# A change to a kernel

A Trainium2 kernel in raw Bass. Each change is traced through the code before it is run; then its result is given, and at the end why.

## The inputs

From the reference program:

~~~python
D_MODEL = 1024
BATCH = 1
SEQ = 1024
DEPTH = 1
DEC_BATCH = 8
DEC_SEQ = 4
PAST_LEN = 8192
PAGE_SIZE = 128
MIX_WIDTH = D_MODEL
POOL_WIDTH = MIX_WIDTH // 2
CONV_WIDTH = MIX_WIDTH - POOL_WIDTH
POOL_WINDOWS = (2, 4, 8, 16)
N_POOL_GROUPS = len(POOL_WINDOWS)
POOL_GROUP = POOL_WIDTH // N_POOL_GROUPS
POOL_STATE = max(POOL_WINDOWS) - 1
CONV_KERNEL = 31
CONV_STATE = CONV_KERNEL - 1
N_IN = POOL_WIDTH + 2 * CONV_WIDTH
PEER_HEADS = 8
PEER_KEY_DIM = 256
PEER_HALF = PEER_KEY_DIM // 2
N_KEYS = 128
N_EXPERTS = N_KEYS * N_KEYS
PEER_TOPK = 16
PEER_BLOCK = 128
N_MOD = 6
EPS = 1e-6
kernel_name = 'hybrid_pool_conformer_peer_adaln_step'
_drawn_inputs = setup_inputs
def setup_inputs(seed: int = 0) -> dict:
    key = jax.random.key(seed)
    ks = jax.random.split(key, 24)
    f32 = jnp.float32
    nrm = lambda k, shp, s: (jax.random.normal(k, shp, f32) * s).astype(f32)
    D = D_MODEL
    return {
        'x_prompt': nrm(ks[0], (BATCH, SEQ, D), 1.0),
        'x_sample': nrm(ks[1], (DEC_BATCH, DEC_SEQ, D), 1.0),
        'state_pool': nrm(ks[2], (DEPTH, DEC_BATCH, POOL_STATE, POOL_WIDTH), 1.0),
        'state_conv': nrm(ks[3], (DEPTH, DEC_BATCH, CONV_STATE, CONV_WIDTH), 0.5),
        'c_prompt': nrm(ks[4], (BATCH, D), 1.0),
        'c_sample': nrm(ks[5], (DEC_BATCH, D), 1.0),
        'w_ada': nrm(ks[6], (DEPTH, D, N_MOD * D), 0.5 * D ** -0.5),
        'b_ada': nrm(ks[7], (DEPTH, N_MOD * D), 0.02),
        'g_norm1': 1.0 + nrm(ks[8], (DEPTH, D), 0.05),
        'g_norm2': 1.0 + nrm(ks[9], (DEPTH, D), 0.05),
        'w_in': nrm(ks[10], (DEPTH, D, N_IN), D ** -0.5),
        'b_in': nrm(ks[11], (DEPTH, N_IN), 0.02),
        'w_pool': nrm(ks[12], (DEPTH, N_POOL_GROUPS, POOL_GROUP, POOL_GROUP), POOL_GROUP ** -0.5),
        'pool_scale': 1.0 + nrm(ks[13], (DEPTH, POOL_WIDTH), 0.1),
        'conv_w': nrm(ks[14], (DEPTH, CONV_KERNEL, 1, CONV_WIDTH), CONV_KERNEL ** -0.5),
        'conv_b': nrm(ks[15], (DEPTH, CONV_WIDTH), 0.02),
        'ln_g': 1.0 + nrm(ks[16], (DEPTH, CONV_WIDTH), 0.05),
        'ln_b': nrm(ks[17], (DEPTH, CONV_WIDTH), 0.02),
        'w_out': nrm(ks[18], (DEPTH, MIX_WIDTH, D), MIX_WIDTH ** -0.5),
        'b_out': nrm(ks[19], (DEPTH, D), 0.02),
        'w_query': nrm(ks[20], (DEPTH, D, PEER_HEADS * PEER_KEY_DIM), D ** -0.5),
        'sub_keys': nrm(ks[21], (DEPTH, PEER_HEADS, 2, N_KEYS, PEER_HALF), PEER_HALF ** -0.5),
        'u_table': nrm(ks[22], (DEPTH, N_EXPERTS, D), D ** -0.5),
        'v_table': nrm(ks[23], (DEPTH, N_EXPERTS, D), PEER_HEADS ** -0.5),
        'g_final': 1.0 + nrm(jax.random.fold_in(key, 99), (D,), 0.05),
    }
def setup_inputs(seed=0):
    import zlib
    import numpy as np
    out = dict(_drawn_inputs(seed))
    spreads = {}
    factors = {'g_norm2': 4.178,
     'b_in': 2.816,
     'pool_scale': 2.735,
     'conv_b': 8.0,
     'ln_g': 6.482,
     'ln_b': 21.447,
     'b_out': 6.887}
    for name, (base, spread) in spreads.items():
        noise = np.random.default_rng([zlib.crc32(name.encode()), seed]).standard_normal(out[name].shape)
        drawn = base * np.exp(spread * noise) if base else spread * noise
        out[name] = __import__('jax').numpy.asarray(drawn.astype(out[name].dtype))
    for name, factor in factors.items():
        out[name] = (out[name] * factor).astype(out[name].dtype)
    return out
~~~

## The kernel

This version passes the check below. Parts that the changes do not touch are left out, as marked.

~~~python
from contextlib import ExitStack
import concourse.bass as bass
from concourse import mybir
F32 = mybir.dt.float32
BF16 = mybir.dt.bfloat16
U32 = mybir.dt.uint32
ALU = mybir.AluOpType
ACT = mybir.ActivationFunctionType
AX = mybir.AxisListType.X
P = 128
D = 1024
KC = D // P
T = 1024
NB = T // P
NS = 8
TS = 4
S = NS * TS
NT = T + S
NR = 1 + NS
NMOD = 6
G = 4
WIN = [2, 4, 8, 16]
PS = 15
CK = 31
CS = CK - 1
GW = G * P
EPS = 1e-6
H = 8
K = 16
NKEY = 128
HALF = 512
CH = 4
RING = 2 * CH
CPH = K // CH
SH1, SC1, GT1, SH2, SC2, GT2 = range(NMOD)
REG = [(0, HALF), (HALF, HALF), (T, S)]
PARTS = 4
PK = H * K // PARTS
PIECES = 6
def build(nc, x_prompt, x_sample, state_pool, state_conv, c_prompt, c_sample, w_ada, b_ada, g_norm1, g_norm2,
          w_in, b_in, w_pool, pool_scale, conv_w, conv_b, ln_g, ln_b, w_out, b_out, w_query, sub_keys,
          u_table, v_table, g_final, y_prompt, y_sample, pool_prompt, conv_prompt, pool_sample, conv_sample):
    x1_dram = nc.dram_tensor("x1_scratch", [NT, D], F32, kind="Internal").ap()
    mod_dram = nc.dram_tensor("mod_scratch", [NR, NMOD * D], F32, kind="Internal").ap()
    with ExitStack() as ctx:
# ... lines 46 to 57 stand in the diff
        def sb(name, shape, dt=F32):
            return ctx.enter_context(nc.sbuf_tensor(name, shape, dt))
        def sem(name):
            return ctx.enter_context(nc.semaphore(name))
        wbuf = sb("wbuf", [P, 3 * KC * HALF])
        ada = wbuf[:, :].rearrange("p (r k n) -> p r k n", r=3, k=KC)
# ... lines 64 to 69 stand in the diff
        flat = h1t[:, :, :].rearrange("p k t -> p (k t)")
        csil = flat[0:NR, 0:D]
        sq = flat[:, 0:G * NT].rearrange("p (c t) -> p c t", c=G)
        st_out = flat[0:S, G * NT:G * NT + 4 * GW].rearrange("p (s n) -> p s n", s=4)
        mixt = sb("mixt", [P, 2 * G, NT])
        mflat = mixt[:, :, :].rearrange("p k t -> p (k t)")
# ... lines 76 to 104 stand in the diff
        rstd = sb("rstd", [P, NB + 1])
        c_in, par_in, g_in, wp_in, bout_in = (sem(n) for n in ("c_in", "par_in", "g_in", "wp_in", "bout_in"))
        ada_in = [sem(f"ada_in{i}") for i in range(3)]
        x_in = [sem(f"x_in{i}") for i in range(3)]
        w_in_in, w_out_in, gt1_in = sem("w_in_in"), sem("w_out_in"), sem("gt1_in")
        const_ready, csil_ready, ct_ps, ct_ready = sem("const_ready"), sem("csil_ready"), sem("ct_ps"), sem("ct_ready")
        par_ps, par_ready = sem("par_ps"), sem("par_ready")
        mod_ps, mod_taken, modrow_ready, modt_ps, modt_ready = (
            sem(n) for n in ("mod_ps", "mod_taken", "modrow_ready", "modt_ps", "modt_ready"))
        mod_stored = sem("mod_stored")
        ss_ready, std_ready, xn_ready, xt_ps, h1_ready = (
            sem(n) for n in ("ss_ready", "std_ready", "xn_ready", "xt_ps", "h1_ready"))
        proj_ps, act_taken, glu_done = sem("proj_ps"), sem("act_taken"), sem("glu_done")
        diff_ready, pool_ps, pool_ready = sem("diff_ready"), sem("pool_ps"), sem("pool_ready")
        new_ready = sem("new_ready")
# ... lines 120 to 126 stand in the diff
            return P if i < NB else S
        def x_rows(i):
            return x_prompt[0, i * P:(i + 1) * P, :] if i < NB else x_sample.rearrange("b t d -> (b t) d")
        @block.sync
        def _(sp):
            sp.dma_start(csil[0:1, :], c_prompt).then_inc(c_in, 16)
            sp.dma_start(csil[1:NR, :], c_sample).then_inc(c_in, 16)
            w_ada_v = w_ada[0].rearrange("(k p) n -> p k n", p=P)
            for n in range(12):
                if n == 1:
                    for row, n_rows, src in ((0, 12, b_in), (12, 4, conv_b), (16, 4, ln_g), (20, 4, ln_b), (24, 4, pool_scale)):
                        sp.dma_start(prow[row:row + n_rows, :], src[0].rearrange("(c p) -> c p", p=P)).then_inc(par_in, 16)
                    sp.dma_start(cwrow[:, :], conv_w[0, :, 0, :].rearrange("j (c p) -> (j c) p", p=P)).then_inc(par_in, 16)
                    sp.dma_start(sprow[:, :], state_pool[0].rearrange("b s n -> (b s) n")).then_inc(par_in, 16)
                    sp.dma_start(scrow[:, :, :], state_conv[0].rearrange("(h b) s n -> (b s) h n", h=2)).then_inc(par_in, 16)
# ... lines 142 to 164 stand in the diff
                sp.wait_ge(xt_ps, NB - 1 + i)
                sp.dma_start(xr[0:rows(i), i % 3], x_rows(i)).then_inc(x_in[i % 3], 16)
# ... lines 167 to 172 stand in the diff
            for b in range(NS):
                sp.dma_start(pool_sample[0, b, PS - TS:PS, :], st_out[b * TS:(b + 1) * TS, 2]).then_inc(st_stored, 16)
                sp.dma_start(conv_sample[0, b, CS - TS:CS, :], st_out[b * TS:(b + 1) * TS, 3]).then_inc(st_stored, 16)
            for i in range(NB + 1):
                sp.wait_ge(x1_ready, i + 1)
                sp.dma_start(x1_dram[i * P:i * P + rows(i), :], xr[0:rows(i), i % 3]).then_inc(x1_stored[i % 3], 16)
                if i + 3 <= NB:
                    sp.wait_ge(x1_stored[i % 3], 16 * (i // 3 + 1))
                    sp.dma_start(xr[0:rows(i + 3), i % 3], x_rows(i + 3)).then_inc(x_in[i % 3], 16)
            for i in range(3):
                sp.wait_ge(x1_stored[i], 16 * 3)
            sp.wait_ge(st_stored, 16 * (4 + 2 * NS))
        @block.gpsimd
        def _(pool):
# ... lines 187 to 194 left out
            pool.memset(zc[:, :, 0:CS], 0.0)
            for g, w in enumerate(WIN):
                for t in range(16):
                    pool.memset(inv[:, g, t:t + 1], 1.0 / min(t + 1, w))
            pool.drain().then_inc(const_ready, 1)
            pool.wait_ge(par_ready, 1)
            for g, w in enumerate(WIN):
                pool.wait_ge(act_taken, 2 * g + 2)
                src, srcs, step = zp[:, g], zps[:, g], 1
                for lvl in range(g + 1):
                    dst, dsts, lo = tree[:, lvl % 2], trees[:, lvl % 2], 2 * step - 1
                    pool.tensor_tensor(dst[:, lo:PS + T], src[:, lo:PS + T], src[:, lo - step:PS + T - step], ALU.add)
# ... lines 207 to 209 left out
                    src, srcs, step = dst, dsts, 2 * step
# ... lines 211 to 222 left out
            pool.drain().then_inc(new_ready, 1)
        @block.scalar
        def _(act):
# ... lines 226 to 243 stand in the diff
                    act.wait_ge(glu_done, c)
                for r, (t0, n) in enumerate(REG):
                    last = act.activation(scr[:, t0:t0 + n], ps[3 * (3 * c % 2) + r][:, 0:n], ACT.Sigmoid,
                                          bias=bi[:, 8 + c:9 + c])
                last.then_inc(act_taken, 1)
                act.wait_ge(proj_ps, 3 * c + 3)
                bank = 3 * ((3 * c + 2) % 2)
                for r in range(2):
                    act.activation(zp[:, c, PS + r * HALF:PS + (r + 1) * HALF], ps[bank + r][:, :], ACT.Identity,
                                   bias=bi[:, c:c + 1])
# ... lines 254 to 256 left out
            for g in range(G):
                act.wait_ge(pool_ps, g + 1)
                for r, (t0, n) in enumerate(REG):
                    last = act.activation(mixt[:, g, t0:t0 + n], ps[3 * (g % 2) + r][:, 0:n], ACT.Copy, scale=psc[:, g:g + 1])
                last.then_inc(pool_ready, 1)
            for s in range(4):
# ... lines 263 to 279 stand in the diff
            dve.tensor_copy(ct[:, :, :], ps[0][:, 0:KC * NR].rearrange("p (k r) -> p k r", k=KC)).then_inc(ct_ready, 1)
            dve.wait_ge(par_ps, 1)
            dve.tensor_copy(par[:, :], ps[1][:, 0:28])
            dve.tensor_copy(cw[:, :, :], ps[1][:, P:P + CK * G].rearrange("p (j c) -> p j c", c=G))
            for g in range(G):
                dve.tensor_copy(zps[:, g, :, 0:PS], ps[2][:, g * NS * PS:(g + 1) * NS * PS].rearrange("p (b s) -> p b s", s=PS))
                for h in range(2):
# ... lines 287 to 295 stand in the diff
                part = modrow[:, col * D:(col + 1) * D]
# ... lines 297 to 325 stand in the diff
                bank = 3 * ((3 * c + 1) % 2)
                for r in range(2):
                    dve.scalar_tensor_tensor(out=zc[:, c, CS + r * HALF:CS + (r + 1) * HALF], in0=ps[bank + r][:, :],
                                             scalar=bi[:, 4 + c:5 + c], in1=scr[:, r * HALF:(r + 1) * HALF],
                                             op0=ALU.add, op1=ALU.mult)
                dve.scalar_tensor_tensor(out=zcs[:, c, :, CS:CS + TS], in0=ps[bank + 2][:, 0:S].rearrange("p (b t) -> p b t", b=NS),
                                         scalar=bi[:, 4 + c:5 + c], in1=scr[:, T:NT].rearrange("p (b t) -> p b t", b=NS),
                                         op0=ALU.add, op1=ALU.mult)
                dve.drain().then_inc(glu_done, 1)
                out_p = mixt[:, G + c, 0:T]
                out_s = mixt[:, G + c, T:NT].rearrange("p (b t) -> p b t", b=NS)
                dve.tensor_scalar(out_p, zc[:, c, 0:T], cw[:, 0, c:c + 1], cb[:, c:c + 1], ALU.mult, ALU.add)
                dve.tensor_scalar(out_s, zcs[:, c, :, 0:TS], cw[:, 0, c:c + 1], cb[:, c:c + 1], ALU.mult, ALU.add)
                for j in range(1, CK):
                    dve.drain()
                    dve.scalar_tensor_tensor(out=out_p, in0=zc[:, c, j:j + T], scalar=cw[:, j, c:c + 1], in1=out_p,
                                             op0=ALU.mult, op1=ALU.add)
# ... lines 343 to 359 stand in the diff
                dve.wait_ge(mix_ps, i + 1)
# ... lines 361 to 367 stand in the diff
        @block.tensor
        def _(pe):
            pe.wait_ge(const_ready, 1)
# ... lines 371 to 384 left out
            for n in range(12):
                pe.wait_ge(ada_in[n % 3], 32 * (n // 3 + 1))
                if n >= 3:
                    pe.wait_ge(mod_taken, n - 2)
                bank = ps[5 + n % 3][0:NR, :]
                pe.matmul(bank, ones1[0:1, 0:NR], ada_b[0:1, n % 3], start=True, stop=False)
# ... lines 391 to 414 stand in the diff
                    if c and t == 0:
                        pe.wait_ge(glu_done, c)
                    if t == 1 and c:
# ... lines 418 to 435 left out
            for s in range(4):
                if s >= 2:
                    pe.wait_ge(st_ready, s - 1)
# ... lines 439 to 444 left out
                last.then_inc(st_ps, 1)
            pe.wait_ge(conv_done, G)
            pe.wait_ge(pool_ready, G)
# ... lines 448 to 482 stand in the diff
        krow = v_ring[:, 0:2, :].rearrange("p a (b k) -> p (a b) k", k=P)
        mod2 = sb("mod2", [P, 3, D])
        gfin = sb("gfin", [P, D])
# ... lines 486 to 490 left out
        h2t = sb("h2t", [P, KC, P])
# ... lines 492 to 515 left out
        dot = sb("dot", [P, K])
        gel = sb("gel", [P, K])
        act_w = sb("act_w", [P, K])
# ... lines 519 to 530 stand in the diff
        turns, fold_ready = sem("turns"), sem("fold_ready")
        top_ready, exp_ready, found, eid_taken, gate_taken = (
            sem(n) for n in ("top_ready", "exp_ready", "found", "eid_taken", "gate_taken"))
        acc_ready, acc_free, fin_ss, fin_std, y_ready, y_stored = (
            sem(n) for n in ("acc_ready", "acc_free", "fin_ss", "fin_std", "y_ready", "y_stored"))
        u_rows, v_rows = u_table[0], v_table[0]
        acc = ps[0:2]
        S2, A2, GT = range(3)
        LAST = NB - 1
# ... lines 540 to 560 stand in the diff
        def _(sp):
            sp.dma_start(x1[:, :], x1_dram[0:P, :]).then_inc(x1_in, 16)
# ... lines 563 to 571 stand in the diff
                sp.wait_ge(h2_ready, f)
                sp.dma_start(x1[:, :], x1_dram[bass.ds(f * P, P), :]).then_inc(x1_in, 16)
            def store(b):
# ... lines 575 to 577 left out
            def y_load(b):
                sp.dma_start(y[:, :], x1_dram[bass.ds(b * P, P), :]).then_inc(y_in, 16)
# ... lines 580 to 588 left out
            for q in range(4):
                sp.dma_start(x1[q * S:(q + 1) * S, :], x1_dram[T:NT, :]).then_inc(x1_in, 16)
# ... lines 591 to 648 left out
        def _(act):
# ... lines 650 to 654 left out
            def root(f, col, ready, done):
                act.wait_ge(ready, f + 1)
                act.activation(st[:, col + 1:col + 2], st[:, col:col + 1], ACT.Sqrt, bias=eps_c[:, :], scale=1.0 / D).then_inc(done, 1)
            def query(f, part):
                if part == 0:
                    act.wait_ge(h2_ps, f + 1)
                    for i in range(2):
                        last = act.activation(h2t[:, 4 * i:4 * i + 4, :], ps[2 + i][:, :].rearrange("p (a t) -> p a t", a=4), ACT.Copy)
                    last.then_inc(h2t_ready, 1)
                act.wait_ge(q_ps, f * PARTS + part + 1)
                act.activation(qt[:, :, :], ps[4][:, :].rearrange("p (a t) -> p a t", a=4), ACT.Copy).then_inc(qt_ready, 1)
            def softmax(f, part):
                act.wait_ge(top_ready, f * PARTS + part + 1)
                g = gaten[:, 2 * part:2 * part + 2, :]
# ... lines 669 to 675 stand in the diff
                    act.activation(act_w[:, c0 + j:c0 + j + 1], gel[:, c0 + j:c0 + j + 1], ACT.Copy,
                                   scale=gate[:, c * CH + j:c * CH + j + 1])
                act.drain()
                act.wait_ge(v_free, n + 1)
                for j in range(CH):
                    last = act.activation(diag[:, c % 2 * CH + j, :], fold[:, :], ACT.Copy, scale=act_w[:, c0 + j:c0 + j + 1])
                last.then_inc(diag_ready, 1)
            def block_steps(b, beside, chunks, is_first=False):
                for c in range(chunks):
                    if c % NCP == 0:
                        part = c // NCP
                        if chunks == NCH:
                            act.wait_ge(found, b * PARTS + part + 1)
                            act.activation(gatec[:, 2 * part:2 * part + 2, :], gaten[:, 2 * part:2 * part + 2, :], ACT.Copy)
                        else:
                            act.wait_ge(found, (b + 1) * PARTS)
# ... lines 692 to 699 left out
                    for df, part in beside["query"].get(c, []):
                        query(b + df, part)
                    for df, part in beside["soft"].get(c, []):
# ... lines 703 to 708 stand in the diff
                block_steps(b, steady, NCH)
            block_steps(LAST, steady, NCH)
            act.wait_ge(const2, 1)
# ... lines 712 to 714 left out
        def _(dve):
            dve.drain().then_inc(u_free, 2)
            dve.drain().then_inc(v_free, 2)
            dve.drain().then_inc(dot_free, CPH)
            dve.drain().then_inc(acc_free, 1)
            dve.wait_ge(const2, 1)
            def norm(f, loads):
                dve.wait_ge(x1_in, 16 * loads)
                dve.tensor_tensor_reduce(scratch[:, :], x1[:, :], x1[:, :], 1.0, 0.0, ALU.mult, ALU.add, st[:, 0:1]).then_inc(ss_done, 1)
# ... lines 724 to 728 left out
                dve.tensor_tensor(h2n[:, :], h2n[:, :], mod2[:, S2], ALU.add).then_inc(h2_ready, 1)
# ... lines 730 to 746 left out
            def key_numbers(a):
                shape = [P, 2, K, K]
# ... lines 749 to 755 left out
            def piece(f, part, i, own=False):
# ... lines 757 to 782 left out
                else:
                    key_numbers(1)
                    if not own:
                        dve.wait_ge(eid_taken, (f - 1) * PARTS + part + 1)
                    dve.scalar_tensor_tensor(out=eidn[:, part * PK:(part + 1) * PK].rearrange("p (a k) -> p a k", a=2),
                                             in0=keyno[:, 0], scalar=float(NKEY), in1=keyno[:, 1], op0=ALU.mult, op1=ALU.add)
                    dve.wait_ge(exp_ready, f * PARTS + part + 1)
# ... lines 790 to 795 left out
            def chunk(n, c, r):
                c0 = c % CPH * CH
                dve.wait_ge(dot_free, n + 1)
                for j in range(CH):
                    slot = c % 2 * CH + j
# ... lines 801 to 808 stand in the diff
                for i in range(2):
                    dve.tensor_tensor(scratch[:, i * HALF:(i + 1) * HALF], acc[i][:, :], mod2[:, GT, i * HALF:(i + 1) * HALF], ALU.mult)
                dve.drain().then_inc(acc_free, 1)
# ... lines 812 to 814 left out
                dve.tensor_tensor_reduce(scratch[:, :], y[:, :], y[:, :], 1.0, 0.0, ALU.mult, ALU.add, st[:, 3:4]).then_inc(fin_ss, 1)
# ... lines 816 to 818 left out
                dve.scalar_tensor_tensor(out=y[:, :], in0=y[:, :], scalar=st[:, 5:6], in1=gfin[:, :], op0=ALU.mult, op1=ALU.mult).then_inc(y_ready, 1)
# ... lines 820 to 845 left out
            dve.wait_ge(mod2_in, 16 * (3 + 4 * NS * 2))
# ... lines 847 to 850 left out
        def _(pe):
# ... lines 852 to 856 left out
            def query(f, part, own=False):
                if part == 0:
                    pe.wait_ge(h2_ready, f + 1)
                    for k in range(KC):
                        last = pe.transpose(ps[2 + k // 4][:, k % 4 * P:(k % 4 + 1) * P], h2n[:, k * P:(k + 1) * P], ident[:, :])
                    last.then_inc(h2_ps, 1)
                    pe.wait_ge(h2t_ready, f + 1)
                if own:
# ... lines 865 to 871 stand in the diff
                pe.wait_ge(s_taken, f * PARTS + part)
                for i in range(4):
                    last = pe.matmul(ps[5][:, i * P:(i + 1) * P], qt[:, i, :], keyt[:, part * 4 + i, :], start=True, stop=True)
                last.then_inc(s_ps, 1)
# ... lines 876 to 879 left out
            def chunk(n, c, r):
                pe.wait_ge(diag_ready, n + 1)
# ... lines 882 to 887 left out
                last.then_inc(v_free, 1)
            def block_steps(b, beside, chunks, is_first=False):
                pe.wait_ge(acc_free, b + 1)
                zero(True)
                for c in range(chunks):
                    chunk(b * NCH + c, c, b * (NCH // 2) + c // 2)
                    for df, part in beside["query"].get(c, []):
                        query(b + df, part, own=is_first and df == 0)
# ... lines 896 to 901 stand in the diff
            block_steps(LAST, steady, NCH)
            block_steps(NB, none_beside, NCP)
# ... lines 904 to 907 left out
def kernel(**inputs):
# ... lines 909 to 914 left out
    for name in _INS:
        a = _np.ascontiguousarray(inputs[name])
        arrays[f"in_{name}_dram"] = a
        args.append(nc.dram_tensor(f"in_{name}_dram", a.shape, _mybir.dt.from_np(a.dtype), kind="ExternalInput").ap())
    for i, shape in enumerate(_OUTS):
        args.append(nc.dram_tensor(f"out_{i}_dram", shape, _mybir.dt.float32, kind="ExternalOutput").ap())
# ... lines 921 to 923 left out
~~~

## The check

Each version is built for the chip and then run in the instruction-level simulator with its race detector on. The run must end, and the outputs must be finite and agree with the reference within bounds. A version can fail by a data race, a semaphore race, a deadlock, NaN or inf, wrong values, a read of memory that it has not written, or a refusal by the build. The simulator fills memory that was never written with NaN and refuses most reads of bytes that still belong to an earlier tile.

## Change 1, to the kernel above

~~~diff
--- before.py
+++ after.py
@@ -46,12 +46,14 @@
         ps = [ctx.enter_context(nc.psum_tensor(f"bank{i}", [P, HALF], F32)) for i in range(8)]
         ident = ctx.enter_context(nc.sbuf_tensor("ident", [P, P], F32))
         eps_c = ctx.enter_context(nc.sbuf_tensor("eps_c", [P, 1], F32))
-        mixer_phase(nc, ps, ident, eps_c, x1_dram, mod_dram, x_prompt, x_sample, state_pool, state_conv, c_prompt,
+        wq = ctx.enter_context(nc.sbuf_tensor("wq", [P, PARTS, KC, HALF], F32))
+        wq_in = [ctx.enter_context(nc.semaphore(f"wq_in{i}")) for i in range(PARTS)]
+        mixer_phase(nc, ps, ident, eps_c, wq, wq_in, w_query, x1_dram, mod_dram, x_prompt, x_sample, state_pool, state_conv, c_prompt,
                     c_sample, w_ada, b_ada, g_norm1, g_norm2, w_in, b_in, w_pool, pool_scale, conv_w, conv_b,
                     ln_g, ln_b, w_out, b_out, pool_prompt, conv_prompt, pool_sample, conv_sample)
-        expert_phase(nc, ps, ident, eps_c, x1_dram, mod_dram, w_query, sub_keys, u_table, v_table, g_final,
+        expert_phase(nc, ps, ident, eps_c, wq, wq_in, x1_dram, mod_dram, sub_keys, u_table, v_table, g_final,
                      y_prompt, y_sample)
-def mixer_phase(nc, ps, ident, eps_c, x1_dram, mod_dram, x_prompt, x_sample, state_pool, state_conv, c_prompt,
+def mixer_phase(nc, ps, ident, eps_c, wq, wq_in, w_query, x1_dram, mod_dram, x_prompt, x_sample, state_pool, state_conv, c_prompt,
                 c_sample, w_ada, b_ada, g_norm1, g_norm2, w_in, b_in, w_pool, pool_scale, conv_w, conv_b,
                 ln_g, ln_b, w_out, b_out, pool_prompt, conv_prompt, pool_sample, conv_sample):
     with ExitStack() as ctx:
@@ -64,6 +66,7 @@
         win = wbuf[:, :].rearrange("p (k n) -> p k n", k=KC)
         wout = wbuf[:, 0:KC * D].rearrange("p (k n) -> p k n", k=KC)
         bout = wbuf[0:1, KC * D:KC * D + D]
+        gt1 = wbuf[:, KC * D + D + NT:KC * D + 2 * D + NT]
         rstd_ln = wbuf[:, KC * D + D:KC * D + D + NT]
         ada_b = sb("ada_b", [1, 3, HALF])
         h1t = sb("h1t", [P, KC, NT])
@@ -76,29 +79,33 @@
         modrow = mflat[0:NR, 0:NMOD * D]
         g1row = mflat[0:NR, NMOD * D:(NMOD + 1) * D]
         g2row = mflat[0:NR, (NMOD + 1) * D:(NMOD + 2) * D]
+        prow = mflat[0:28, (NMOD + 2) * D:(NMOD + 2) * D + P]
+        cwrow = mflat[0:CK * G, (NMOD + 2) * D + P:(NMOD + 2) * D + 2 * P]
         xr = sb("xr", [P, 3, D])
         scr = sb("scr", [P, NT])
-        zp = sb("zp", [P, G, PS + T])
-        zps = sb("zps", [P, G, NS, PS + TS])
-        zc = sb("zc", [P, G, CS + T])
-        zcs = sb("zcs", [P, G, NS, CS + TS])
-        tree = sb("tree", [P, 2, PS + T])
-        trees = sb("trees", [P, 2, NS, PS + TS])
-        gt1 = sb("gt1", [P, D])
+        wqflat = wq[:, :, :, :].rearrange("p a k n -> p (a k n)")
+        at = 0
+        def share(*shape):
+            nonlocal at
+            n = 1
+            for x in shape:
+                n *= x
+            at += n
+            names = " ".join("abc"[:len(shape)])
+            return wqflat[:, at - n:at].rearrange(f"p ({names}) -> p {names}", **dict(zip("abc", shape)))
+        zp, zps = share(G, PS + T), share(G, NS, PS + TS)
+        zc, zcs = share(G, CS + T), share(G, NS, CS + TS)
+        tree, trees = share(2, PS + T), share(2, NS, PS + TS)
+        sprow, scrow, wp = share(GW)[0:NS * PS], share(2, GW)[0:NS * CS // 2], share(G, P)
+        new_rows = share(2, G * S).rearrange("p a (g t) -> p a g t", g=G)
+        inv = share(G, 16)
         gt1s = sb("gt1s", [S, D])
         ct = sb("ct", [P, KC, NR])
-        prow = sb("prow", [28, P])
-        cwrow = sb("cwrow", [CK * G, P])
         par = sb("par", [P, 28])
         cw = sb("cw", [P, CK, G])
         bi, cb, lg, lb, psc = par[:, 0:12], par[:, 12:16], par[:, 16:20], par[:, 20:24], par[:, 24:28]
-        sprow = sb("sprow", [NS * PS, GW])
-        scrow = sb("scrow", [NS * CS // 2, 2, GW])
         modt = sb("modt", [P, 2, KC, NR])
-        wp = sb("wp", [P, G, P])
-        inv = sb("inv", [P, G, 16])
         ones1 = sb("ones1", [1, P])
-        new_rows = sb("new_rows", [P, 2, G, S])
         mean_w = sb("mean_w", [P, P])
         ss = sb("ss", [P, NB + 1])
         std = sb("std", [P, NB + 1])
@@ -120,7 +127,9 @@
         conv_done, st_ps, st_ready, st_stored = sem("conv_done"), sem("st_ps"), sem("st_ready"), sem("st_stored")
         mean_ps, xc_ready, sq_ready, var_ps, lnstd_ready, yn_ready, cm_ready = (
             sem(n) for n in ("mean_ps", "xc_ready", "sq_ready", "var_ps", "lnstd_ready", "yn_ready", "cm_ready"))
-        mix_ps, x1_ready = sem("mix_ps"), sem("x1_ready")
+        mix_ps, x1_ready, xt_taken = sem("mix_ps"), sem("x1_ready"), sem("xt_taken")
+        XB = ((2, 3), (4, 0))
+        OB = ((6, 7), (0, 1), (2, 3))
         x1_stored = [sem(f"x1_stored{i}") for i in range(3)]
         block = ctx.enter_context(nc.Block())
         def rows(i):
@@ -142,23 +151,22 @@
                     sp.dma_start(g1row, g_norm1.broadcast_to([NR, D])).then_inc(g_in, 16)
                     sp.dma_start(g2row, g_norm2.broadcast_to([NR, D])).then_inc(g_in, 16)
                     sp.dma_start(wp[:, :, :], w_pool[0].rearrange("g c d -> c g d")).then_inc(wp_in, 16)
+                    for i in range(3):
+                        sp.dma_start(xr[0:rows(i), i % 3], x_rows(i)).then_inc(x_in[i % 3], 16)
                 if n >= 3:
                     sp.wait_ge(mod_ps, n - 2)
                 sp.dma_start(ada[:, n % 3], w_ada_v[:, :, n * HALF:(n + 1) * HALF]).then_inc(ada_in[n % 3], 16)
                 sp.dma_start(ada_b[:, n % 3], b_ada[:, n * HALF:(n + 1) * HALF]).then_inc(ada_in[n % 3], 16)
-            for i in range(3):
-                sp.dma_start(xr[0:rows(i), i % 3], x_rows(i)).then_inc(x_in[i % 3], 16)
-            sp.wait_ge(mod_ps, 12)
-            sp.dma_start(win, w_in[0].rearrange("(k p) n -> p k n", p=P)).then_inc(w_in_in, 16)
+                if 4 <= n < 10:
+                    i = n - 1
+                    sp.wait_ge(xt_ps, i - 2)
+                    sp.dma_start(xr[0:rows(i), i % 3], x_rows(i)).then_inc(x_in[i % 3], 16)
+            w_in_v = w_in[0].rearrange("(k p) n -> p k n", p=P)
+            for ready, k0, k1 in ((10, 0, 2), (11, 2, 5), (12, 5, KC)):
+                sp.wait_ge(mod_ps, ready)
+                sp.dma_start(win[:, k0:k1], w_in_v[:, k0:k1]).then_inc(w_in_in, 16)
             sp.wait_ge(modrow_ready, 1)
             sp.dma_start(mod_dram, modrow).then_inc(mod_stored, 16)
-            for i in range(3, NB + 1):
-                sp.wait_ge(xt_ps, i - 2)
-                sp.dma_start(xr[0:rows(i), i % 3], x_rows(i)).then_inc(x_in[i % 3], 16)
-            sp.wait_ge(mod_stored, 16)
-            sp.dma_start(gt1[:, :], mod_dram[0:1, GT1 * D:(GT1 + 1) * D].broadcast_to([P, D])).then_inc(gt1_in, 16)
-            for r in range(NS):
-                sp.dma_start(gt1s[r * TS:(r + 1) * TS, :], mod_dram[1 + r:2 + r, GT1 * D:(GT1 + 1) * D].broadcast_to([TS, D])).then_inc(gt1_in, 16)
             sp.dma_start(pool_sample[0, :, 0:PS - TS, :], state_pool[0, :, TS:PS, :]).then_inc(st_stored, 16)
             sp.dma_start(conv_sample[0, :, 0:CS - TS, :], state_conv[0, :, TS:CS, :]).then_inc(st_stored, 16)
             for i in range(3):
@@ -167,6 +175,14 @@
             sp.wait_ge(proj_ps, 12)
             sp.dma_start(wout, w_out[0].rearrange("(k p) n -> p k n", p=P)).then_inc(w_out_in, 16)
             sp.dma_start(bout, b_out).then_inc(bout_in, 16)
+            sp.wait_ge(mod_stored, 16)
+            sp.dma_start(gt1[:, :], mod_dram[0:1, GT1 * D:(GT1 + 1) * D].broadcast_to([P, D])).then_inc(gt1_in, 16)
+            for r in range(NS):
+                sp.dma_start(gt1s[r * TS:(r + 1) * TS, :], mod_dram[1 + r:2 + r, GT1 * D:(GT1 + 1) * D].broadcast_to([TS, D])).then_inc(gt1_in, 16)
+            sp.wait_ge(conv_done, G)
+            sp.wait_ge(st_ps, 4)
+            for q in range(PARTS):
+                sp.dma_start(wq[:, q], w_query[0, :, q * HALF:(q + 1) * HALF].rearrange("(k p) n -> p k n", p=P)).then_inc(wq_in[q], 16)
             sp.wait_ge(st_ready, 4)
             sp.dma_start(pool_prompt[0, 0], st_out[0:PS, 0]).then_inc(st_stored, 16)
             sp.dma_start(conv_prompt[0, 0], st_out[0:CS, 1]).then_inc(st_stored, 16)
@@ -226,18 +242,22 @@
             act.wait_ge(c_in, 32)
             act.activation(csil, csil, ACT.Silu).then_inc(csil_ready, 1)
             act.wait_ge(const_ready, 1)
+            def x_evac(i):
+                act.wait_ge(xt_ps, i + 1)
+                for h in range(2):
+                    if i < NB:
+                        last = act.activation(h1t[:, 4 * h:4 * h + 4, i * P:(i + 1) * P],
+                                              ps[XB[i % 2][h]][:, :].rearrange("p (k t) -> p k t", k=4), ACT.Copy)
+                    elif h == 0:
+                        last = act.activation(h1t[:, :, T:NT], ps[XB[0][0]][:, 0:KC * S].rearrange("p (k t) -> p k t", k=KC), ACT.Copy)
+                last.then_inc(xt_taken, 1)
             for i in range(NB + 1):
                 n = rows(i)
                 act.wait_ge(ss_ready, i + 1)
                 act.activation(std[0:n, i:i + 1], ss[0:n, i:i + 1], ACT.Sqrt, bias=eps_c[0:n, :], scale=1.0 / D).then_inc(std_ready, 1)
-                if i < NB:
-                    act.wait_ge(modt_ready, 1)
-                    act.wait_ge(xt_ps, i + 1)
-                    for k in range(KC):
-                        last = act.activation(h1t[:, k, i * P:(i + 1) * P],
-                                              ps[2 + 2 * (i % 2) + k // 4][:, k % 4 * P:(k % 4 + 1) * P],
-                                              ACT.Identity, bias=modt[:, 0, k, 0:1], scale=modt[:, 1, k, 0:1])
-                    last.then_inc(h1_ready, 1)
+                if i:
+                    x_evac(i - 1)
+            x_evac(NB)
             for c in range(G):
                 act.wait_ge(proj_ps, 3 * c + 1)
                 if c:
@@ -263,17 +283,18 @@
                 act.wait_ge(st_ps, s + 1)
                 n = (PS, CS, S, S)[s]
                 act.activation(st_out[0:n, s], ps[6 + s % 2][0:n, :], ACT.Copy).then_inc(st_ready, 1)
-            act.wait_ge(xc_ready, 1)
-            for c in range(G):
-                last = act.activation(sq[:, c], mixt[:, G + c], ACT.Square)
-            last.then_inc(sq_ready, 1)
-            act.wait_ge(var_ps, 1)
             for r, (t0, n) in enumerate(REG):
-                last = act.activation(rstd_ln[:, t0:t0 + n], ps[3 + r][:, 0:n], ACT.Sqrt, bias=eps_c[:, :])
-            last.then_inc(lnstd_ready, 1)
-            for c in range(G):
-                act.wait_ge(yn_ready, c + 1)
-                act.activation(mixt[:, G + c], mixt[:, G + c], ACT.Silu, bias=lb[:, c:c + 1], scale=lg[:, c:c + 1]).then_inc(cm_ready, 1)
+                act.wait_ge(xc_ready, r + 1)
+                act.activation(sq[:, :, t0:t0 + n], mixt[:, G:2 * G, t0:t0 + n], ACT.Square).then_inc(sq_ready, 1)
+            for r, (t0, n) in enumerate(REG):
+                act.wait_ge(var_ps, r + 1)
+                act.activation(rstd_ln[:, t0:t0 + n], ps[3 + r][:, 0:n], ACT.Sqrt, bias=eps_c[:, :]).then_inc(lnstd_ready, 1)
+            for r, (t0, n) in enumerate(REG):
+                act.wait_ge(yn_ready, r + 1)
+                for c in range(G):
+                    m = mixt[:, G + c, t0:t0 + n]
+                    last = act.activation(m, m, ACT.Silu, bias=lb[:, c:c + 1], scale=lg[:, c:c + 1])
+                last.then_inc(cm_ready, 1)
         @block.vector
         def _(dve):
             dve.wait_ge(ct_ps, 1)
@@ -287,9 +308,25 @@
                     n = NS * CS // 2
                     dve.tensor_copy(zcs[:, g, h * 4:h * 4 + 4, 0:CS], ps[3 + h][:, g * n:(g + 1) * n].rearrange("p (b s) -> p b s", s=CS))
             dve.drain().then_inc(par_ready, 1)
+            def squares(i):
+                n = rows(i)
+                dve.wait_ge(x_in[i % 3], 16 * (i // 3 + 1))
+                dve.tensor_tensor_reduce(scr[0:n, 0:D], xr[0:n, i % 3], xr[0:n, i % 3], 1.0, 0.0, ALU.mult, ALU.add,
+                                         ss[0:n, i:i + 1]).then_inc(ss_ready, 1)
+                dve.drain()
+            def normed(i):
+                n = rows(i)
+                dve.wait_ge(std_ready, i + 1)
+                dve.reciprocal(rstd[0:n, i:i + 1], std[0:n, i:i + 1])
+                dve.drain()
+                dve.tensor_scalar(xr[0:n, i % 3], xr[0:n, i % 3], rstd[0:n, i:i + 1], None, ALU.mult).then_inc(xn_ready, 1)
             for n in range(12):
                 dve.wait_ge(mod_ps, n + 1)
                 dve.tensor_copy(modrow[:, n * HALF:(n + 1) * HALF], ps[5 + n % 3][0:NR, :]).then_inc(mod_taken, 1)
+                if 1 <= n <= NB + 1:
+                    squares(n - 1)
+                if 2 <= n <= NB + 2:
+                    normed(n - 2)
             dve.drain()
             dve.wait_ge(g_in, 32)
             for col, grow in ((SC1, g1row), (SC2, g2row)):
@@ -297,29 +334,17 @@
                 last = dve.scalar_tensor_tensor(out=part, in0=part, scalar=1.0, in1=grow, op0=ALU.add, op1=ALU.mult)
             dve.drain().then_inc(modrow_ready, 1)
             dve.wait_ge(modt_ps, 1)
-            dve.tensor_copy(modt[:, :, :, :], ps[1][:, 0:2 * KC * NR].rearrange("p (a k r) -> p a k r", a=2, k=KC)).then_inc(modt_ready, 1)
-            def squares(i):
-                n = rows(i)
-                dve.wait_ge(x_in[i % 3], 16 * (i // 3 + 1))
-                dve.tensor_tensor_reduce(scr[0:n, 0:D], xr[0:n, i % 3], xr[0:n, i % 3], 1.0, 0.0, ALU.mult, ALU.add,
-                                         ss[0:n, i:i + 1]).then_inc(ss_ready, 1)
-            squares(0)
-            for i in range(NB + 1):
-                n = rows(i)
-                dve.drain()
-                if i < NB:
-                    squares(i + 1)
-                dve.wait_ge(std_ready, i + 1)
-                dve.reciprocal(rstd[0:n, i:i + 1], std[0:n, i:i + 1])
-                dve.drain()
-                dve.tensor_scalar(xr[0:n, i % 3], xr[0:n, i % 3], rstd[0:n, i:i + 1], None, ALU.mult).then_inc(xn_ready, 1)
-            dve.wait_ge(xt_ps, NB + 1)
+            dve.tensor_copy(modt[:, :, :, :], ps[1][:, 0:2 * KC * NR].rearrange("p (a k r) -> p a k r", a=2, k=KC))
+            dve.drain()
+            dve.wait_ge(xt_taken, NB + 1)
+            for k in range(KC):
+                dve.tensor_scalar(h1t[:, k, 0:T], h1t[:, k, 0:T], modt[:, 1, k, 0:1], modt[:, 0, k, 0:1], ALU.mult, ALU.add)
             shape = [P, KC, NS, TS]
             hs = h1t[:, :, T:NT].rearrange("p k (b t) -> p k b t", b=NS)
-            xs = ps[2][:, 0:KC * S].rearrange("p (k b t) -> p k b t", k=KC, b=NS)
-            dve.tensor_tensor(hs, xs, modt[:, 1, :, 1:NR].unsqueeze(3).broadcast_to(shape), ALU.mult)
+            dve.tensor_tensor(hs, hs, modt[:, 1, :, 1:NR].unsqueeze(3).broadcast_to(shape), ALU.mult)
             dve.drain()
-            dve.tensor_tensor(hs, hs, modt[:, 0, :, 1:NR].unsqueeze(3).broadcast_to(shape), ALU.add).then_inc(h1_ready, 1)
+            dve.tensor_tensor(hs, hs, modt[:, 0, :, 1:NR].unsqueeze(3).broadcast_to(shape), ALU.add)
+            dve.drain().then_inc(h1_ready, 1)
             for c in range(G):
                 dve.wait_ge(proj_ps, 3 * c + 2)
                 dve.wait_ge(act_taken, 2 * c + 1)
@@ -343,17 +368,16 @@
                     dve.scalar_tensor_tensor(out=out_s, in0=zcs[:, c, :, j:j + TS], scalar=cw[:, j, c:c + 1], in1=out_s,
                                              op0=ALU.mult, op1=ALU.add)
                 dve.drain().then_inc(conv_done, 1)
-            dve.wait_ge(mean_ps, 1)
-            for c in range(G):
-                for r, (t0, n) in enumerate(REG):
-                    dve.tensor_tensor(mixt[:, G + c, t0:t0 + n], mixt[:, G + c, t0:t0 + n], ps[r][:, 0:n], ALU.subtract)
-            dve.drain().then_inc(xc_ready, 1)
-            dve.wait_ge(lnstd_ready, 1)
-            dve.reciprocal(rstd_ln, rstd_ln)
-            dve.drain()
-            dve.wait_ge(sq_ready, 1)
-            for c in range(G):
-                dve.tensor_tensor(mixt[:, G + c], mixt[:, G + c], rstd_ln, ALU.mult).then_inc(yn_ready, 1)
+            for r, (t0, n) in enumerate(REG):
+                dve.wait_ge(mean_ps, r + 1)
+                m = mixt[:, G:2 * G, t0:t0 + n]
+                dve.tensor_tensor(m, m, ps[r][:, 0:n].unsqueeze(1).broadcast_to([P, G, n]), ALU.subtract).then_inc(xc_ready, 1)
+            for r, (t0, n) in enumerate(REG):
+                dve.wait_ge(lnstd_ready, r + 1)
+                dve.reciprocal(rstd_ln[:, t0:t0 + n], rstd_ln[:, t0:t0 + n])
+                dve.drain()
+                m = mixt[:, G:2 * G, t0:t0 + n]
+                dve.tensor_tensor(m, m, rstd_ln[:, t0:t0 + n].unsqueeze(1).broadcast_to([P, G, n]), ALU.mult).then_inc(yn_ready, 1)
             dve.wait_ge(gt1_in, 16 * (1 + NS))
             for i in range(NB + 1):
                 n = rows(i)
@@ -361,7 +385,7 @@
                 dve.wait_ge(x_in[i % 3], 16 * (3 + i // 3 + 1))
                 g = gt1 if i < NB else gt1s
                 for h in range(2):
-                    dve.tensor_tensor(scr[0:n, h * HALF:(h + 1) * HALF], ps[2 * (i % 3) + h][0:n, :], g[0:n, h * HALF:(h + 1) * HALF], ALU.mult)
+                    dve.tensor_tensor(scr[0:n, h * HALF:(h + 1) * HALF], ps[OB[i % 3][h]][0:n, :], g[0:n, h * HALF:(h + 1) * HALF], ALU.mult)
                 dve.drain()
                 dve.tensor_tensor(xr[0:n, i % 3], xr[0:n, i % 3], scr[0:n, 0:D], ALU.add).then_inc(x1_ready, 1)
                 dve.drain()
@@ -391,24 +415,25 @@
                 for k in range(KC):
                     last = pe.matmul(bank, ct[:, k, :], ada[:, n % 3, k], start=False, stop=(k == KC - 1))
                 last.then_inc(mod_ps, 1)
+                if n == 3:
+                    pe.wait_ge(par_ready, 1)
+                if n >= 3:
+                    i = n - 3
+                    pe.wait_ge(xn_ready, i + 1)
+                    if i >= 2:
+                        pe.wait_ge(xt_taken, i - 1)
+                    for k in range(KC):
+                        out = ps[XB[i % 2][k // 4]][:, k % 4 * P:(k % 4 + 1) * P] if i < NB else ps[XB[0][0]][:, k * S:(k + 1) * S]
+                        last = pe.transpose(out, xr[0:rows(i), i % 3, k * P:(k + 1) * P], ident[0:rows(i), 0:rows(i)])
+                    last.then_inc(xt_ps, 1)
             pe.wait_ge(modrow_ready, 1)
-            pe.wait_ge(par_ready, 1)
             for a, col in enumerate((SH1, SC1)):
                 for k in range(KC):
                     last = pe.transpose(ps[1][:, (a * KC + k) * NR:(a * KC + k + 1) * NR],
                                         modrow[:, col * D + k * P:col * D + (k + 1) * P], ident[0:NR, 0:NR])
             last.then_inc(modt_ps, 1)
-            for i in range(NB + 1):
-                n = rows(i)
-                pe.wait_ge(xn_ready, i + 1)
-                if i >= 2:
-                    pe.wait_ge(h1_ready, i - 1)
-                for k in range(KC):
-                    out = ps[2 + 2 * (i % 2) + k // 4][:, k % 4 * P:(k % 4 + 1) * P] if i < NB else ps[2][:, k * S:(k + 1) * S]
-                    last = pe.transpose(out, xr[0:n, i % 3, k * P:(k + 1) * P], ident[0:n, 0:n])
-                last.then_inc(xt_ps, 1)
-            pe.wait_ge(w_in_in, 16)
-            pe.wait_ge(h1_ready, NB + 1)
+            pe.wait_ge(w_in_in, 16 * 3)
+            pe.wait_ge(h1_ready, 1)
             for c in range(G):
                 for t, n in enumerate((8 + c, 4 + c, c)):
                     m = 3 * c + t
@@ -448,35 +473,36 @@
             for r, (t0, w) in enumerate(REG):
                 for c in range(G):
                     last = pe.matmul(ps[r][:, 0:w], mean_w[:, :], mixt[:, G + c, t0:t0 + w], start=(c == 0), stop=(c == G - 1))
-            last.then_inc(mean_ps, 1)
-            pe.wait_ge(sq_ready, 1)
+                last.then_inc(mean_ps, 1)
             for r, (t0, w) in enumerate(REG):
+                pe.wait_ge(sq_ready, r + 1)
                 for c in range(G):
                     last = pe.matmul(ps[3 + r][:, 0:w], mean_w[:, :], sq[:, c, t0:t0 + w], start=(c == 0), stop=(c == G - 1))
-            last.then_inc(var_ps, 1)
+                last.then_inc(var_ps, 1)
             pe.wait_ge(w_out_in, 16)
             pe.wait_ge(bout_in, 16)
+            pe.wait_ge(st_ready, 4)
             pe.wait_ge(lnstd_ready, 1)
-            pe.wait_ge(cm_ready, G)
             for i in range(NB + 1):
                 n = rows(i)
                 if i >= 3:
                     pe.wait_ge(x1_ready, i - 2)
+                if i in (0, 4, 8):
+                    pe.wait_ge(cm_ready, i // 4 + 1)
                 for h in range(2):
-                    bank = ps[2 * (i % 3) + h][0:n, :]
+                    bank = ps[OB[i % 3][h]][0:n, :]
                     pe.matmul(bank, ones1[0:1, 0:n], bout[:, h * HALF:(h + 1) * HALF], start=True, stop=False)
                     for k in range(KC):
                         last = pe.matmul(bank, mixt[:, k, i * P:i * P + n], wout[:, k, h * HALF:(h + 1) * HALF],
                                          start=False, stop=(k == KC - 1))
                 last.then_inc(mix_ps, 1)
-def expert_phase(nc, ps, ident, eps_c, x1_dram, mod_dram, w_query, sub_keys, u_table, v_table, g_final,
+def expert_phase(nc, ps, ident, eps_c, wq, wq_in, x1_dram, mod_dram, sub_keys, u_table, v_table, g_final,
                  y_prompt, y_sample):
     with ExitStack() as ctx:
         def sb(name, shape, dt=F32):
             return ctx.enter_context(nc.sbuf_tensor(name, shape, dt))
         def sem(name):
             return ctx.enter_context(nc.semaphore(name))
-        wq = sb("wq", [P, KC, 2 * H * P])
         keyt = sb("keyt", [P, 2 * H, NKEY])
         u_ring = sb("u_ring", [P, RING, D])
         v_ring = sb("v_ring", [P, RING, D])
@@ -519,12 +545,11 @@
         diag = sb("diag", [P, RING, P])
         zeros = sb("zeros", [1, HALF], BF16)
         st = sb("st", [P, 6])
-        wq_in = [sem(f"wq_in{i}") for i in range(PARTS)]
         key_in, mod2_in, gfin_in, x1_in, y_in = (sem(n) for n in ("key_in", "mod2_in", "gfin_in", "x1_in", "y_in"))
         u_in = [sem(f"u_in{i}") for i in range(RING)]
         v_in = [sem(f"v_in{i}") for i in range(RING)]
-        u_free, v_free, dot_free, dot_ready, gel_done, diag_ready = (
-            sem(n) for n in ("u_free", "v_free", "dot_free", "dot_ready", "gel_done", "diag_ready"))
+        u_free, v_free, dot_free, diag_ready = (
+            sem(n) for n in ("u_free", "v_free", "dot_free", "diag_ready"))
         const2, key_ps, key_ready = sem("const2"), sem("key_ps"), sem("key_ready")
         ss_done, std_done, h2_ready, h2_ps, h2t_ready = (sem(n) for n in ("ss_done", "std_done", "h2_ready", "h2_ps", "h2t_ready"))
         q_ps, qt_ready, s_ps, s_taken = sem("q_ps"), sem("qt_ready"), sem("s_ps"), sem("s_taken")
@@ -540,21 +565,26 @@
         NCH = H * CPH
         NCP = NCH // PARTS
         steady = {"norm": {0: 1}, "query": {}, "piece": {}, "soft": {}}
-        first = {"norm": {9: 1}, "query": {}, "piece": {}, "soft": {}}
         for part in range(PARTS):
             steady["query"][1 + 6 * part] = [(1, part)]
             for i in range(PIECES):
                 steady["piece"][3 + 6 * part + i] = [(1, part, i)]
             steady["soft"][3 + 6 * part + PIECES - 2] = [(1, part)]
-            if part:
-                first["query"][3 * part - 3] = [(0, part)]
-                for i in range(PIECES):
-                    first["piece"].setdefault(3 * part - 3 + i // 2, []).append((0, part, i))
-                first["soft"][3 * part - 3 + (PIECES - 2) // 2] = [(0, part)]
-            first["query"][10 + 4 * part] = [(1, part)]
-            for i, late in enumerate((0, 0, 1, 2, 2, 3)):
-                first["piece"].setdefault(11 + 4 * part + late, []).append((1, part, i))
-            first["soft"][11 + 4 * part + 2] = [(1, part)]
+        steps = [(0, part, i) for part in range(1, PARTS) for i in range(PIECES)] + ["norm", "gap", "gap"]
+        steps += [(1, part, i) for part in range(PARTS) for i in range(PIECES)]
+        first = {"norm": {}, "query": {}, "piece": {}, "soft": {}}
+        for n, step in enumerate(steps):
+            c = n * (NCH - 1) // len(steps)
+            if step == "norm":
+                first["norm"][c] = 1
+                first["query"].setdefault(c + 1, []).append((1, 0))
+            elif step != "gap":
+                df, part, i = step
+                first["piece"].setdefault(c, []).append(step)
+                if i == 0 and (df, part) not in ((0, PARTS - 1), (1, PARTS - 1)):
+                    first["query"].setdefault(c + 1, []).append((df, part + 1))
+                if i == PIECES - 2:
+                    first["soft"].setdefault(c, []).append((df, part))
         none_beside = {"norm": {}, "query": {}, "piece": {}, "soft": {}}
         block = ctx.enter_context(nc.Block())
         @block.sync
@@ -563,9 +593,6 @@
             for a, col in enumerate((SH2, SC2, GT2)):
                 sp.dma_start(mod2[:, a], mod_dram[0:1, col * D:(col + 1) * D].broadcast_to([P, D])).then_inc(mod2_in, 16)
             sp.dma_start(krow, sub_keys[0].rearrange("h p m k -> m (h p) k")).then_inc(key_in, 16)
-            for q in range(PARTS):
-                sp.dma_start(wq[:, :, q * HALF:(q + 1) * HALF],
-                             w_query[0, :, q * HALF:(q + 1) * HALF].rearrange("(k p) n -> p k n", p=P)).then_inc(wq_in[q], 16)
             sp.dma_start(gfin[:, :], g_final.rearrange("(a d) -> a d", a=1).broadcast_to([P, D])).then_inc(gfin_in, 16)
             sp.dma_start(y[:, :], x1_dram[0:P, :]).then_inc(y_in, 16)
             def x1_load(f):
@@ -669,7 +696,7 @@
                 act.activation(g, g, ACT.Exp).then_inc(exp_ready, 1)
             def chunk(n, c, fold):
                 c0 = c % CPH * CH
-                act.wait_ge(dot_ready, n + 1)
+                act.wait_ge(u_free, n + 3)
                 act.activation(gel[:, c0:c0 + CH], dot[:, c0:c0 + CH], ACT.Gelu).then_inc(dot_free, 1)
                 act.drain()
                 for j in range(CH):
@@ -703,6 +730,7 @@
                         softmax(b + df, part)
             root(0, 0, ss_done, std_done)
             query(0, 0)
+            query(0, 1)
             softmax(0, 0)
             block_steps(0, first, NCH, True)
             with act.Fori(1, LAST) as b:
@@ -801,8 +829,8 @@
                     dve.wait_ge(u_in[slot], 16 * (r + 1))
                     last = dve.tensor_tensor_reduce(u_ring[:, slot], u_ring[:, slot], h2c[:, :], 1.0, 0.0, ALU.mult, ALU.add,
                                                     dot[:, c0 + j:c0 + j + 1])
-                dve.drain().then_inc(dot_ready, 1)
-                dve.drain().then_inc(u_free, 1)
+                last.then_inc(u_free, 1)
+                dve.drain()
             def finish(b, loads, mods):
                 dve.wait_ge(acc_ready, b + 1)
                 dve.wait_ge(mod2_in, 16 * mods)
@@ -865,7 +893,7 @@
                     pe.wait_ge(wq_in[part], 16)
                 for i in range(4):
                     for k in range(KC):
-                        last = pe.matmul(ps[4][:, i * P:(i + 1) * P], wq[:, k, (part * 4 + i) * P:(part * 4 + i + 1) * P], h2t[:, k, :],
+                        last = pe.matmul(ps[4][:, i * P:(i + 1) * P], wq[:, part, k, i * P:(i + 1) * P], h2t[:, k, :],
                                          start=(k == 0), stop=(k == KC - 1))
                 last.then_inc(q_ps, 1)
                 pe.wait_ge(qt_ready, f * PARTS + part + 1)
@@ -896,6 +924,7 @@
                 zero(False).then_inc(acc_ready, 1)
             pe.wait_ge(const2, 1)
             query(0, 0, own=True)
+            query(0, 1, own=True)
             block_steps(0, first, NCH, True)
             with pe.Fori(1, LAST) as b:
                 block_steps(b, steady, NCH)
~~~

### Trace

**Step 1. Inventory, in diff order.**
- Head: `wq` becomes an outer tensor [P,4,8,512], with `wq_in` beside it.
- `gt1` moves into `wbuf`. `prow` and `cwrow` move into `mflat`. `zp` through `inv` become views of `wq`.
- New names: `xt_taken`, `XB`, `OB`.
- SP: x loads move into the ada loop, `win` comes in three pieces, `gt1` loads late, and `wq` loads in the mixer.
- ACT: `x_evac`, LayerNorm per region.
- DVE: `squares` and `normed` join the ada loop, modulation happens in place, LayerNorm per region, banks from `OB`.
- PE: transposes join the ada loop, with per-region `mean_ps` and `var_ps`, and new waits before the output projection.
- Expert phase: `dot_ready` is replaced by `u_free`, the `first` schedule is rebuilt, an extra `query(0, 1)` is added, and `wq` is indexed by part.

**Step 2. Do the views fit?** The shares are 4156+608+4216+1088+2078+304+512+1024+512+256+64 = 14818 elements, within `wq`'s 16384. `mflat` has 8448 columns: `prow` takes 8192..8320 and `cwrow` 8320..8448, exactly to the end. In `wbuf` (12288), `rstd_ln` is 9216..10272 and `gt1` 10272..11296. All are disjoint.

**Step 3. Mixer space in bytes.** 512+4+65536 (`wq`) +49152+6144+33792+33792+12288+4224+4096+288+112+496+576+512+512+108 = 212144. About 208 KiB is 212992. Padding nineteen tensors by under 32 bytes each still fits. The old sum was near 211000.

**Step 4. `win` over the ada slots.** Slots are 4096 wide. k 0..2 covers 0..3072 in slot 0, last read by n=9, and the wait is `mod_ps` 10. k 2..5 reaches 7680 in slots 0 and 1, wait 11. The rest waits for 12. PE waits for 48, the full total of the three DMAs. This is sound.

**Step 5. Ada loop: does it deadlock?**
- DVE trip 1 runs squares(0). Trip 2 runs squares(1) and normed(0), giving `xn_ready` 1.
- PE trip 3 needs `par_ready` and `xn_ready` 1, then gives `xt_ps` 1.
- SP trip 4 issues its ada DMAs first, then waits for `xt_ps` 1 and loads x3.
- PE trip 4 needs `xn_ready` 2, from DVE trip 3. DVE trip 4 needs `mod_ps` 5 and x3; both arrive.
- Middle: SP n=7 loads x6 after `xt_ps` 4, which is tile 3 leaving slot 0.
- Last: SP n=9 waits for `xt_ps` 6 and loads x8. DVE n=9 squares it, n=10 norms it, and PE n=11 waits for `xn_ready` 9.
- ACT takes std(i) before `x_evac(i-1)`, so PE's `xt_taken` i-1 is reachable.

No cycle appears.

**Step 6. Banks in that loop.** Even tiles use 2,3 and odd tiles 4,0; ada uses 5..7, modt uses 1. Could parameters still sit in 1..4? `pe.wait_ge(par_ready, 1)` at n=3 closes that. Bank 0 holds ct, which DVE copies out before `ct_ready`. PE's wait for it is in left-out lines, but in-order DVE makes `par_ready` cover that read too. Tile i≥2 waits for `xt_taken` i-1, the evacuation of tile i-2.

**Step 7. In-place modulation.** `dve.wait_ge(xt_taken, NB + 1)` gives all ACT writes of `h1t`, and `modt` is drained first. The sample multiply is drained before the add. The final drain raises `h1_ready` to 1, and PE waits for 1.

**Step 8. `modrow` store.** SP stores `modrow` from `mflat` after `modrow_ready`. DVE later writes `mixt[:, G + c, 0:T]`, flat 4224 upward at c=0, overlapping `modrow` up to 6144 on nine partitions. What orders them? DVE waits for `proj_ps` and `act_taken`. The printed waits for `mod_stored` are only on SP. Formerly the x3..x8 loads sat behind the store on the queue, and now they precede it. The Trainium skill's DMA page says same-queue DMAs do not complete in order, so that placement never gave an order. The passing version needed some other edge. PE lines 418 to 435, which lead to `proj_ps`, are left out and unchanged. The question stays open and is the largest risk.

**Step 9. `wq` load over the shared views.** It waits for `conv_done` 4 and `st_ps` 4. DVE's conv reads end at `conv_done`. PE's pool matmuls, which read `wp`, precede the state transposes in order. Pool's reads feed `diff_ready` and `new_ready`, whose PE waits are left out but unchanged. ACT wrote `zp` before those reads. Expert PE waits for `wq_in[part]`, so a load still in flight at the block's end is covered.

**Step 10. LayerNorm by region.** Mean uses banks 0,1,2 and variance 3,4,5. Square r waits for `xc_ready` r+1, and the variance matmul for `sq_ready` r+1. DVE's in-place multiply waits for `lnstd_ready` r+1, after ACT's square of that region. Each subtraction has one PSUM input, broadcast with step 0. Output tiles 0..3, 4..7 and 8 need `cm_ready` 1, 2 and 3; tile 4 starts at token 512, so the trips match.

**Step 11. `OB` banks.** Tile 0 uses 6,7, covered by `st_ready` 4. Tile 1 uses 0,1 and tile 2 uses 2,3. `cm_ready` 1 follows `yn_ready` 1, which follows all three subtractions on DVE, clearing 0..2. Bank 3 is cleared by `lnstd_ready` 1. Tile 3 onward waits for `x1_ready` i-2. `gt1` is loaded after `proj_ps` 12 and `mod_stored`, and DVE waits for 144 = 16·9.

**Step 12. `u_free` for `dot_ready`.** It starts at 2, so after chunk n it is n+3, exactly ACT's wait. All increments come from DVE. The fourth reduce carries the increment and earlier ones complete before it on the FIFO engine.

**Step 13. `first` schedule.** There are 45 steps, c = n·31//45. Part 1 pieces fall at c = 0,0,1,2,2,3, part 2 at 4..7, part 3 at 8..11. These precede ACT's `found` needs at 8, 16 and 24. Norm is at 12 and query(1,0) at 13, with its pieces from 14. Query(0,2) at 1 needs `s_taken` 2 from c=0. Query(1,3) at 23 follows piece (1,2,0) at 22. Last piece: n=44, c=30. Softmax(1,3) at 29 follows ACT's gate copy at 24, and eid part 3 is rewritten at 30, after Pool's turn at 24. The extra query(0,1) on PE needs `s_taken` 1, from DVE's own first part, and ACT has the matching call before softmax.

**Step 14. Weighing.** Counts, banks and space all close. The one open place is the `modrow` store against DVE's `mixt` write, a possible B if only queue placement ordered it before. The riskiest new access, the `wq` load over live mixer views, is closed by `sp.wait_ge(conv_done, G)` and `sp.wait_ge(st_ps, 4)`. The forecast is a pass, with a data race as the main alternative.

Verdict before the run: it passes the check (chance of passing: 66 in 100).

### Result

The version failed with a data race.

~~~text
RaceCondition: Single-core race (core 0)
WRITE(mixt) without proper synchronization with prior op READ(mixt) that updates mod_stored to 16, but this WRITE only waited on mod_stored >= 0. The prior op is SDMA packets on HWDGE queue of SP (qSPDynamicHW) engines 0,1,2,3,4,5,6,7,8 (#49 on engine 0).
Prior Instruction I-120 :  SP DMACopy wait:S[modrow_ready]>=1 out=[dt.float32@mod_scratch_set:[[6144, 9], [1, 6144]]] in=[dt.float32@mixt_set:[[8448, 9], [1, 6144]]] queue=qSPDynamicHW mode=Copy oob_is_err=True cce_op=AluOpType.bypass single_packet=False ant_dge_precooked=True  update:S[mod_stored]+=16
Current Instruction I-624 : DVE TensorScalarPtr out=[dt.float32@mixt_set+4224:[[8448, 128], [1, 1024]]] in=[dt.float32@wq_set+4764:[[16384, 128], [1, 1024]], dt.float32@cw_set:[[124, 128], [1, 1]], dt.float32@par_set+12:[[28, 128], [1, 1]]] op0=AluOpType.mult reverse0=False op1=AluOpType.add reverse1=False apply_transpose=False is_tensor_scalar_addr=False is_scalar_tensor_tensor=False is_tensor_tensor_scan=False negate_second_output=False 
~~~

## Trying a fix

Step 8 names this pair. I-120, SP's store out of `modrow`, reads columns 0..6144 of nine partitions of `mixt`; I-624, the c=0 write of `out_p`, starts at 4224 and waited for `mod_stored` 0. The old x3..x8 loads stood behind the store: a later packet's write follows an earlier packet's read in one ring, and `x_in` carried that to DVE. Moving them cut it. One DVE wait before the projection loop also covers ACT's `mixt` writes through `glu_done`.

~~~diff
--- before.py
+++ after.py
@@ -346,4 +346,5 @@
             dve.tensor_tensor(hs, hs, modt[:, 0, :, 1:NR].unsqueeze(3).broadcast_to(shape), ALU.add)
             dve.drain().then_inc(h1_ready, 1)
+            dve.wait_ge(mod_stored, 16)
             for c in range(G):
                 dve.wait_ge(proj_ps, 3 * c + 2)
~~~

The only increment of `mod_stored` is the store's 16, so the wait means that every read of `modrow` is over. SP issues the store after `modrow_ready`, which DVE has already given, and nothing between needs a later DVE step, so no cycle arises. ACT's pool writes into `mixt` follow `glu_done`. No space or count changes. The remaining risk is a second fault hidden behind this one, in the shared `wq` views or the rebuilt `first` schedule. Chance of passing: 77 in 100.

The patched version failed with a data race.

~~~text
RaceCondition: Single-core race (core 0)
WRITE(mixt) without proper synchronization with prior op READ(mixt) that updates mod_stored to 16, but this WRITE only waited on mod_stored >= 0. The prior op is SDMA packets on HWDGE queue of SP (qSPDynamicHW) engines 0,1,2,3,4,5,6,7,8 (#49 on engine 0).
Prior Instruction I-120 :  SP DMACopy wait:S[modrow_ready]>=1 out=[dt.float32@mod_scratch_set:[[6144, 9], [1, 6144]]] in=[dt.float32@mixt_set:[[8448, 9], [1, 6144]]] queue=qSPDynamicHW mode=Copy oob_is_err=True cce_op=AluOpType.bypass single_packet=False ant_dge_precooked=True  update:S[mod_stored]+=16
Current Instruction I-283 :  PL TensorTensor out=[dt.float32@mixt_set:[[8448, 128], [1, 16]]] in=[dt.float32@wq_set+10083:[[16384, 128], [1, 16]], dt.float32@wq_set+14754:[[16384, 128], [1, 16]]] op=AluOpType.mult 
~~~

### A second try, on top of the first

The first cause was right, but its patch fell short. I-624 is no longer reported; the same store I-120 now meets I-283, a Pool write of `mixt` columns 0..16. Pool starts group 0 after `act_taken` 2, which ACT reaches after `proj_ps` 3, which PE reaches after `h1_ready` 1. The DVE wait stood behind that increment, so neither Pool nor ACT's first trip inherited it; `glu_done` 1 binds ACT only from its second trip. Before the change, DVE's `x_in` waits for x3..x8, whose packets followed the store's reads, stood in front of the `h1_ready` increments. A repair can supply the order there. Moving the one wait in front of the drain that raises `h1_ready` covers DVE, PE, ACT and Pool at once.

~~~diff
--- before.py
+++ after.py
@@ -345,6 +345,6 @@
             dve.drain()
             dve.tensor_tensor(hs, hs, modt[:, 0, :, 1:NR].unsqueeze(3).broadcast_to(shape), ALU.add)
+            dve.wait_ge(mod_stored, 16)
             dve.drain().then_inc(h1_ready, 1)
-            dve.wait_ge(mod_stored, 16)
             for c in range(G):
                 dve.wait_ge(proj_ps, 3 * c + 2)
~~~

Every write of `mixt` by DVE, Pool or ACT now follows `h1_ready`, and that follows `mod_stored` 16. SP needs only `mod_ps` 12 and `modrow_ready` for the store, both given before DVE reaches this wait, so no cycle arises. No count or space changes. What remains is a different fault that this race hid, chiefly in the `wq` views shared by Pool and DVE or in the expert schedule. Chance of passing: 82 in 100.

The patched version passed the check.

The passing check confirms that one DVE wait in front of `h1_ready` orders Pool's, ACT's and DVE's later writes; no chip ran it. It cures the race but over-orders: the projections wait for the store though they do not write `mixt`. By the printed lines, a Pool wait beside the first patch's DVE wait would have been enough, since ACT reaches its `mixt` writes only after `glu_done` 3. In the first try, "every read of `modrow` is over" does not follow from `mod_stored` alone: PE's transposes read `modrow` too, and DVE's earlier wait for `modt_ps` covers those. The forecast's "Every write of `mixt`" is false, since DVE's copies into `modrow` come earlier. "SP needs only" is too: SP also passes `xt_ps` 6.

## Why change 1 failed

By the Trainium skill's DMA page, an increment is a strongly ordered write that lands after every earlier write of its SDMA engine. For the store's reads a weaker rule is enough: within one ring, a later packet's write comes after an earlier packet's read. The store ran on engines 0 to 8, all of which a 16-engine load covers, so the full `x_in` count of a load behind it showed that the reads were over.

The rule for the second run is that a wait protects another engine's write only if that engine is ordered after the wait. Pool reaches its write through `act_taken`, ACT, `proj_ps`, PE and `h1_ready`, so a DVE wait counts for it only in front of the `h1_ready` increment.

A chip could be harmed too: nothing made the writes wait for the DMA's read, and overwritten values would go into `mod_dram` and the expert phase. How often timing would hide this is not run.

The trace in hindsight. Step 8 found the first pair, then left it open: "The passing version needed some other edge." It held that queue placement "never gave an order". Completion is not FIFO when the later DMA uses fewer engines, but here the later loads use 16 engines and the store nine, and only the store's reads had to be over. The old edge was therefore printed, and the diff removes it by putting the loads inside the ada loop.

Step 8 also missed other writers of those columns, among them Pool's write at column 0, which the second run reported, and ACT's writes to `mixt[:, g, ...]` over flat 0 to 4223. The patched version orders all of them after the store. Step 14 then put the chance on a pass and named the `wq` load as the riskiest access, though that one had closing waits and this one had none. The recounted totals of steps 2, 3 and 13 hold.

To carry over. When DMA loads are moved ahead of a store on the same queue, check whether waits on those loads were what ordered later writes over the store's source, by every engine that writes there; the later DMA's full count covers the store's reads if it uses all the store's engines.
